# A change to a kernel

A Trainium2 kernel in raw Bass. Each change is traced through the code before it is run; then its result is given, and at the end why.

## The inputs

From the reference program:

~~~python
D_MODEL = 1024
BATCH = 1
SEQ = 512
DEPTH = 1
N_MEM = 256
XATTN_HEADS = 4
XATTN_HEAD_DIM = D_MODEL // XATTN_HEADS
D_FF = 2816
GLA_HEADS = 4
GLA_DK = 64
GLA_DV = 128
GLA_KEY_W = GLA_HEADS * GLA_DK
GLA_VAL_W = GLA_HEADS * GLA_DV
GATE_RANK = 16
GATE_TAU = 16.0
CHUNK = 64
CONV_W = 512
CONV_K = 3
D_MIX = GLA_VAL_W + CONV_W
EPS = 1e-6
IN_SPLITS = (GLA_KEY_W, GLA_KEY_W, GLA_VAL_W, GLA_VAL_W, GATE_RANK, GATE_RANK,
             CONV_W, CONV_W, CONV_W)
D_IN = sum(IN_SPLITS)
DEPTH_2 = 2
N_MIXERS = 2
N_META = 16
N_HEADS = 16
QK_NOPE_DIM = 64
QK_ROPE_DIM = 32
QK_HEAD_DIM = QK_NOPE_DIM + QK_ROPE_DIM
V_HEAD_DIM = 64
Q_LORA_RANK = 384
KV_LORA_RANK = 256
ROPE_THETA = 10000.0
Q_BLOCK = 128
POOL_WINDOWS = (2, 4, 8, 16)
N_POOL_GROUPS = len(POOL_WINDOWS)
POOL_GROUP_DIM = D_MODEL // N_POOL_GROUPS
CONV_WIDTH = 3
NORM_EPS = 1e-6
N_MLA_LAYERS = len(range(0, DEPTH_2, N_MIXERS))
N_POOL_LAYERS = DEPTH_2 - N_MLA_LAYERS
_drawn_inputs = setup_inputs
def setup_inputs(seed=0):
    out = dict(first_inputs(seed))
    for name, value in second_inputs(seed + 1).items():
        if name != "x":
            out[name + "_2"] = value
    return out
def setup_inputs(seed=0):
    import zlib
    import numpy as np
    out = dict(_drawn_inputs(seed))
    spreads = {}
    factors = {'ffn1_norm': 3.031,
     'gla_norm': 5.481,
     'conv_b': 3.444,
     'xattn_norm': 8.0,
     'mem_norm': 7.861,
     'ffn2_norm': 5.431,
     'ffn_conv_b_2': 5.291}
    for name, (base, spread) in spreads.items():
        noise = np.random.default_rng([zlib.crc32(name.encode()), seed]).standard_normal(out[name].shape)
        drawn = base * np.exp(spread * noise) if base else spread * noise
        out[name] = __import__('jax').numpy.asarray(drawn.astype(out[name].dtype))
    for name, factor in factors.items():
        out[name] = (out[name] * factor).astype(out[name].dtype)
    return out
~~~

## The kernel

This version passes the check below. Parts that the changes do not touch are left out, as marked.

~~~python
from contextlib import ExitStack
import numpy as np
import concourse.bass as bass
from concourse import mybir
F32 = mybir.dt.float32
F32R = mybir.dt.float32r
U32 = mybir.dt.uint32
ALU = mybir.AluOpType
ACT = mybir.ActivationFunctionType
AX = mybir.AxisListType
P = 128
D = 1024
KD = D // P
S1 = 512
META = 16
S2 = S1 + META
CW = S2 // 2
F = 2816
FT = F // P
# ... lines 20 to 23 left out
GH, GDK, GDV, CHUNK = 4, 64, 128, 64
NCH = S1 // CHUNK
MH, NOPE, ROPE, VD = 16, 64, 32, 64
# ... lines 27 to 29 left out
RAW, SPLIT = 4, 2
SLOT = 8 * P
NEG = -float(2 ** 127)
C_ID, C_ONE, C_MF, C_MB, C_NEG, C_NEGM, C_DUP, C_ROPE, C_COR, C_RST = 0, 128, 256, 384, 512, 640, 656, 784, 1312, 1376
C_END = 1888
# ... lines 35 to 70 left out
class Signal:
    def __init__(self, sem):
        self.sem = sem
        self.order = {}
        self.done = 0
    def declare(self, *keys):
        for k in keys:
            assert k not in self.order, k
            self.order[k] = len(self.order) + 1
    def at(self, key):
        return self.order[key]
    def inc(self, ins, key):
        self.done += 1
        assert self.order[key] == self.done, (key, self.done)
        ins.then_inc(self.sem, 1)
    def wait(self, eng, key):
        eng.wait_ge(self.sem, self.order[key])
class Unit:
    def __init__(self, kt, cols, src, form=None):
        self.kt, self.cols, self.src, self.form = kt, cols, src, form
        self.raw_cols = cols // P * (NOPE + ROPE) if form == "rotary" else cols
class Loop:
    def __init__(self, count, units):
        assert len(units) == 4
        self.count, self.units = count, units
# ... lines 96 to 99 left out
def program(nc, ctx, A, out):
    def sb(name, shape, dt=F32, scope=ctx):
        return scope.enter_context(nc.sbuf_tensor(name, shape, dt))
    def sem(name):
        return ctx.enter_context(nc.semaphore(name))
    X = sb("X", [P, KD, S2])
    XHI = sb("XHI", [P, KD, S2], F32R)
    XLO = sb("XLO", [P, KD, S2], F32R)
    raw = sb("raw", [P, RAW, SLOT])
    w_hi = sb("w_hi", [P, SPLIT, SLOT], F32R)
    w_lo = sb("w_lo", [P, SPLIT, SLOT], F32R)
    const = sb("const", [P, C_END])
# ... lines 112 to 118 left out
    ident = const[:, C_ID:C_ID + P]
    ones = const[:, C_ONE:C_ONE + P]
    def column(name, index, tile, n=1):
        for g, group in enumerate(GROUP_ROWS):
            at = 0
# ... lines 124 to 134 left out
    M = sb("M", [P, KD, S2], scope=ffn_scope)
# ... lines 136 to 178 left out
    m_sd = sb("m_sd", [P, MEM + 2], scope=xat)
    m_rn = sb("m_rn", [P, MEM + 2], scope=xat)
    m_rt = sb("m_rt", [P, MEM + 2], scope=xat)
    xk = sb("xk", [P, KD, MEM], scope=xat)
    xv = sb("xv", [P, 2, D], scope=xat)
    xq = sb("xq", [P, KD, S1], scope=xat)
    xp = sb("xp", [P, 3, MEM], scope=xat)
    xpt = sb("xpt", [P, 2, 2, S1], scope=xat)
# ... lines 187 to 194 stand in the diff
    ckv_hi = sb("ckv_hi", [P, 2, S2], F32R, mla)
    ckv_lo = sb("ckv_lo", [P, 2, S2], F32R, mla)
# ... lines 197 to 203 stand in the diff
    mst = sb("mst", [P, 16, 5, 3], scope=mla)
    mla.close()
    pool_scope = ExitStack()
    sb("M_place_pool", [P, KD, S2], scope=pool_scope)
    pa = sb("pa", [P, KD, S2 + 16], scope=pool_scope)
    pb = sb("pb", [P, 2, S2 + 16], scope=pool_scope)
    pc = sb("pc", [P, 2, S2 + 16], scope=pool_scope)
# ... lines 211 to 217 left out
    PS = [ctx.enter_context(nc.psum_tensor(f"PS{i}", [P, 2, 512], F32)) for i in range(4)]
    raw_loaded = [sem(f"raw_loaded{s}") for s in range(RAW)]
    hi_done = sem("hi_done")
    lo_done = sem("lo_done")
    unit_summed = sem("unit_summed")
    unit_read = sem("unit_read")
# ... lines 224 to 249 left out
    x_ready = Signal(sem("x_ready"))
    cols_ready = sem("cols_ready")
    turned = Signal(sem("turned"))
    pe_mix = Signal(sem("pe_mix"))
    act_mix = Signal(sem("act_mix"))
    dve_mix = Signal(sem("dve_mix"))
    pe_x = Signal(sem("pe_x"))
# ... lines 257 to 262 stand in the diff
    def tiled(w, kt, c0, width):
        return w[0:kt * P, c0:c0 + width].rearrange("(k p) m -> p k m", p=P)
    def by_tile(w, k0, kt):
        return w[k0 * P:(k0 + kt) * P, :].rearrange("(k p) (f m) -> p k f m", p=P, m=P)
    def ffn_units(wg, wu, wd, u_tile0):
        segs = []
        gv, uv = by_tile(wg, 0, KD), by_tile(wu, 0, KD)
# ... lines 270 to 278 left out
    def straight(view, kt, width=P, form=None):
        return Unit(kt, width, lambda i, v=view: v, form)
# ... lines 281 to 302 left out
    VH = 4
# ... lines 304 to 354 left out
    def sp_unit(sp, n, it, u):
        if n >= RAW or not (isinstance(it, int) and it == 0):
            sp.wait_ge(lo_done, later(n, it, 1 - RAW))
# ... lines 358 to 373 left out
    def pool_unit(pool, n, it, u):
# ... lines 375 to 378 left out
        ins.then_inc(lo_done, 1)
    def act_hi(act, n, it, u):
        act.wait_ge(raw_loaded[n % RAW], 16 * (n // RAW + 1) if isinstance(it, int) and it == 0
                    else 16 * it + 16 * (n // RAW + 1))
        if n >= SPLIT or not (isinstance(it, int) and it == 0):
            act.wait_ge(unit_summed, later(n, it, 1 - SPLIT))
        for d, r, _ in hi_lo_pieces(n, u, w_hi):
# ... lines 386 to 388 left out
    def hi_to(act, n):
        while hi_next[0] <= min(n, NUNITS - 1):
            act_hi(act, hi_next[0], 0, FLAT[hi_next[0]])
            hi_next[0] += 1
    def psv(pair, blk):
        return PS[pair][:, 0, :] if blk == 1 else PS[pair][:, :, 0:CW]
# ... lines 395 to 406 left out
    def pe_unit(pe, n, it, u, ahi, alo, outs, ready=None, cols0=0, signal=True, wait=True):
        if wait:
            if n >= 4 or not (isinstance(it, int) and it == 0):
                pe.wait_ge(unit_read, later(n, it, -3))
            pe.wait_ge(lo_done, later(n, it, 1))
        s = n % SPLIT
        for k in range(u.kt):
            if ready:
                ready(k)
            c0 = k * u.cols + cols0
            wh, wl = w_hi[:, s, c0:c0 + P], w_lo[:, s, c0:c0 + P]
# ... lines 418 to 423 left out
        if signal:
            ins.then_inc(unit_summed, 1)
    def outs_of(pair, blk):
        return [(PS[pair][:, c, 0:w], c0, w) for c, c0, w in chunks(blk)]
# ... lines 428 to 430 left out
        for ps, c, w in outs_of(pair, blk):
# ... lines 432 to 435 left out
        for ps, c, w in outs_of(pair, blk):
# ... lines 437 to 448 left out
    def step_link(eng, sm):
        n = [0]
        def link(ins):
            n[0] += 1
            ins.then_inc(sm, 1)
            eng.wait_ge(sm, n[0])
        return link
    block = ctx.enter_context(nc.Block())
    S_FFN1, S_MIX, S_XAT, S_FFN2, S_FIN, S_MLA, S_MLAP, S_CF0, S_CF0P, S_POOL, S_POOLP, S_CF1, S_CF1P = range(13)
# ... lines 458 to 487 left out
    def dve_acc(dve, s, m, j, w):
        dve.wait_ge(sq_done, m + (KD * s + 1))
        if static(m) and m == 0:
            nc.vector.tensor_copy(acc[:, 0:w], sq[:, 0, 0:w]).then_inc(acc_done, 1)
        else:
            dve.wait_ge(acc_done, m + KD * s)
            nc.vector.tensor_tensor(acc[:, 0:w], acc[:, 0:w], sq[:, j % 2, 0:w], ALU.add).then_inc(acc_done, 1)
# ... lines 495 to 504 left out
        return nc.scalar.activation(dst, dst, ACT.Exp, scale=-0.5)
    def newton(link, r, v, t, s, last=None):
# ... lines 507 to 509 left out
    def dve_norm(dve, link, s, pair, blk, rc=0):
# ... lines 511 to 517 left out
        nc.vector.tensor_scalar(sv(ms[:, 0:w], blk), psv(pair, blk), 1.0 / D, EPS, ALU.mult, ALU.add).then_inc(norm_ms, 1)
# ... lines 519 to 530 left out
    def act_start(act):
        for g, group in enumerate(GROUP_ROWS):
            at = 0
            for name, index, n in group:
# ... lines 535 to 537 left out
                act.dma_start(rows[at:at + n, g, :], v.rearrange("(f p) -> f p", p=P)).then_inc(rows_in, 16)
# ... lines 539 to 619 left out
    def act_ffn(act, name, blk, inv, s, after):
# ... lines 621 to 623 left out
        for pi, (f0, nt) in enumerate(PARTS):
# ... lines 625 to 631 left out
            def up(it, n=n, pi=pi, f0=f0, count=count):
                for a in range(2):
# ... lines 634 to 638 left out
                    if blk == 2:
                        f = (f0 + a) + 2 * it
                        nc.scalar.activation(g_conv[:, :], g_buf[:, 2:], ACT.Identity, scale=tap(inv - 2, 2, f),
                                             bias=tap(inv - 2, 3, f)).then_inc(conv_tap, 1)
# ... lines 643 to 730 left out
    def dve_post(dve, link, i, s, n, gain, d_next=None, g_next=None):
# ... lines 732 to 778 left out
        at = c // 2
# ... lines 780 to 783 left out
        def unit(j, ready=None):
# ... lines 785 to 895 left out
        for at, k in enumerate(MIXO_ORDER):
# ... lines 897 to 913 left out
        link = lambda ins: act_link(act, ins)
# ... lines 915 to 995 left out
    def dve_mixer(dve, link):
# ... lines 997 to 1046 left out
        dve.wait_ge(unit_summed, n + 9)
# ... lines 1048 to 1053 left out
        def states(i):
# ... lines 1055 to 1057 left out
            for at, c in enumerate(order):
                for a in range(2):
                    p0 = GDK * a
# ... lines 1061 to 1098 left out
        pe_mix.wait(dve, ("kt", 3))
# ... lines 1100 to 1113 left out
        def lower(h):
            src = o_gla[:, h % 2, :] if h < 4 else cv[:, h - 4, :]
            dve.wait_ge(x_hi, KD * D_MIXO + MIXO_ORDER.index(h) + 1)
            nc.vector.tensor_tensor(lo(h, 1), src, hi(h, 1).bitcast(F32), ALU.subtract).then_inc(x_lo, 1)
        def normed(h):
# ... lines 1119 to 1122 left out
            if h >= 2:
                dve.wait_ge(x_lo, KD * D_MIXO + MIXO_ORDER.index(h - 2) + 1)
# ... lines 1125 to 1147 left out
    def pe_xat(pe):
# ... lines 1149 to 1170 left out
        for j in range(KD):
            m = n + KD + j
            pe.wait_ge(lo_done, m + 1)
            s, hf = m % SPLIT, j // 4
            for kk in range(2):
                k = 2 * (j % 4) + kk
                wh, wl = w_hi[:, s, kk * 512:(kk + 1) * 512], w_lo[:, s, kk * 512:(kk + 1) * 512]
# ... lines 1178 to 1182 left out
            ins.then_inc(unit_summed, 1)
# ... lines 1184 to 1194 left out
        def score(i):
            h, t = i // 4, i % 4
            if i >= 3:
                act_x.wait(pe, ("p", i - 3))
            for kk in range(2):
                ins = nc.tensor.matmul(XS[i % 3], xq[:, 2 * h + kk, t * P:(t + 1) * P], xk[:, 2 * h + kk, :],
                                       start=(kk == 0), stop=(kk == 1))
            pe_x.inc(ins, ("s", i))
        def turn(i):
            dve_x.wait(pe, ("pn", i))
            if i:
                act_x.wait(pe, ("tc", i - 1))
            for mt in range(2):
                ins = nc.tensor.transpose(XT[:, mt * P:(mt + 1) * P], xp[:, i % 3, mt * P:(mt + 1) * P], ident)
            pe_x.inc(ins, ("t", i))
        def values(h):
            act_x.wait(pe, ("tc", 4 * h + 3))
            if h >= 2:
                pe.wait_ge(x_lo, KD * D_XATO + 2 * (h - 2) + 2)
            for dt in range(2):
                for mt in range(2):
                    ins = nc.tensor.matmul(PS[2 + h % 2][:, dt, :], xv[:, mt, h * XHD + dt * P:h * XHD + (dt + 1) * P],
                                           xpt[:, h % 2, mt, :], start=(mt == 0), stop=(mt == 1))
            pe_x.inc(ins, ("pv", h))
# ... lines 1219 to 1230 left out
    def act_xat(act):
# ... lines 1232 to 1251 left out
        def probs(i):
            dve_x.wait(act, ("max", i))
            if i >= 3:
                pe_x.wait(act, ("t", i - 3))
            act_x.inc(nc.scalar.activation(xp[:, i % 3, :], XS[i % 3], ACT.Exp, bias=xst[:, i, 0:1],
                                           accum_out=xst[:, i, 1:2]), ("p", i))
        def turned_copy(i):
            h, t = i // 4, i % 4
            pe_x.wait(act, ("t", i))
            if h >= 2:
                pe_x.wait(act, ("pv", h - 2))
            act_x.inc(nc.scalar.activation(xpt[:, h % 2, :, t * P:(t + 1) * P], XT.rearrange("p (m q) -> p m q", m=2),
                                           ACT.Copy), ("tc", i))
        def upper(h):
            pe_x.wait(act, ("pv", h))
            for dt in range(2):
                nc.scalar.activation(hi(2 * h + dt, 1), PS[2 + h % 2][:, dt, :], ACT.Copy).then_inc(x_hi, 1)
# ... lines 1269 to 1279 left out
    def dve_xat(dve, link):
# ... lines 1281 to 1296 left out
        for j in range(KD):
            dve.wait_ge(unit_summed, n + j + 1)
            nc.vector.tensor_tensor(xk[:, j, :], PS[(n + j) % 4][:, 0, 0:MEM], m_rn[:, 0:MEM], ALU.mult).then_inc(unit_read, 1)
        for hf in range(2):
            dve.wait_ge(unit_summed, n + KD + 4 * hf + 4)
# ... lines 1302 to 1308 left out
        for j in range(KD):
            dve.wait_ge(unit_summed, n + j + 1)
# ... lines 1311 to 1313 left out
        def maximum(i):
            pe_x.wait(dve, ("s", i))
            dve_x.inc(nc.vector.tensor_reduce(xst[:, i, 0:1], XS[i % 3], AX.X, ALU.max, negate=True), ("max", i))
        def scaled(i):
            act_x.wait(dve, ("p", i))
            link(nc.vector.reciprocal(xst[:, i, 2:3], xst[:, i, 1:2]))
            dve_x.inc(nc.vector.tensor_scalar(xp[:, i % 3, :], xp[:, i % 3, :], xst[:, i, 2:3], None, ALU.mult), ("pn", i))
        def lower(h):
            for dt in range(2):
                dve.wait_ge(x_hi, KD * D_XATO + 2 * h + dt + 1)
                nc.vector.tensor_tensor(lo(2 * h + dt, 1), PS[2 + h % 2][:, dt, :], hi(2 * h + dt, 1).bitcast(F32),
                                        ALU.subtract).then_inc(x_lo, 1)
# ... lines 1326 to 1339 left out
    def act_fin(act):
        act_sqrt(act, S_FIN, S1)
        for k in range(KD):
            x_ready.wait(act, ("fin", k))
            act_split(act, D_MLA, k, k, 2, G_PRE[0])
            act_square(act, S_MLA, k, k, X[:, k, :], S2)
    def dve_fin(dve, link):
        dve_norm(dve, link, S_FIN, (PHASE["ffn2"] + 68) % 4, 1)
        for k in range(KD + 1):
            if k < KD:
                x_ready.inc(nc.vector.scalar_tensor_tensor(xt(k, 1), xt(k, 1), G_FIN(k), rn[:, 0:S1], ALU.mult, ALU.mult),
# ... lines 1351 to 1405 stand in the diff
        return ckv_hi[:, t - 3, :], ckv_lo[:, t - 3, :], column("mla_kv_norm_2", 0, t - 3), r_kv, t - 3
    def two(ap):
# ... lines 1408 to 1417 stand in the diff
        for j in range(1, 6):
            if j == 3:
                pe.wait_ge(norm_ms, S_MLA + 1)
            pe_unit(pe, n + j, 0, FLAT[n + j], lambda k: hi(k, 2), lambda k: lo(k, 2), outs_of((n + j) % 4, 2))
        n += 6
        pe.wait_ge(unit_read, n)
        dve_m.wait(pe, ("cacc", 4))
        for pair, src in ((0, acc), (1, r_kv)):
            for ps, c, w in outs_of(pair, 2):
                nc.tensor.matmul(ps, ones, src[:, c:c + w], start=True, stop=True)
        for j in range(5):
            ins = nc.tensor.matmul(PS[2][:, 0, j:j + 1], r_kv[:, TOK0[j]:TOK0[j] + P], ones[:, 0:1], start=True, stop=True)
        pe_m.inc(ins, "sums")
        dve_m.wait(pe, "kr")
# ... lines 1432 to 1539 stand in the diff
        act_sqrt(act, S_MLA, S2)
        for t in range(5):
            hi_to(act, n + t + 2)
            act.wait_ge(unit_read, n + t + 1)
            h, _, g, _, _ = latent(t)
            act_m.inc(nc.scalar.activation(h, cq[:, t % 3, :], ACT.Identity, scale=g), ("chi", t))
            if t >= 2:
                dve_m.wait(act, ("cacc", t - 2))
            act_m.inc(nc.scalar.activation(sq[:, t % 2, 0:S2], cq[:, t % 3, :], ACT.Square), ("csq", t))
        hi_to(act, n + 7)
        dve_m.wait(act, "qms")
        act_m.inc(act_rsqrt(act, sd[:, 0:S2], ms[:, 0:S2]), "qsd")
# ... lines 1552 to 1595 stand in the diff
            act_square(act, S_MLAP, m, m, M[:, m, :], S2)
    def dve_mla(dve, link):
        n = PHASE["mla"]
        dve_norm(dve, link, S_MLA, (n + 3) % 4, 2)
        R = rn[:, 0:S2]
        for t in range(5):
            dve.wait_ge(unit_summed, n + t + 1)
            if t >= 3:
                act_m.wait(dve, ("csq", t - 3))
            nc.vector.tensor_tensor(two(cq[:, t % 3, :]), psv((n + t) % 4, 2), two(R), ALU.mult).then_inc(unit_read, 1)
            h, l, g, a, at = latent(t)
            act_m.wait(dve, ("chi", t))
            dve_m.inc(nc.vector.scalar_tensor_tensor(l, cq[:, t % 3, :], g, h.bitcast(F32), ALU.mult, ALU.subtract), ("clo", t))
            act_m.wait(dve, ("csq", t))
            if at == 0:
                dve_m.inc(nc.vector.tensor_copy(a[:, 0:S2], sq[:, t % 2, 0:S2]), ("cacc", t))
            else:
                dve_m.wait(dve, ("cacc", t - 1))
                dve_m.inc(nc.vector.tensor_tensor(a[:, 0:S2], a[:, 0:S2], sq[:, t % 2, 0:S2], ALU.add), ("cacc", t))
        dve.wait_ge(unit_summed, n + 6)
        rope = const[:, C_ROPE:C_ROPE + S2]
        nc.vector.tensor_tensor(two(q4[:, 0, :]), psv((n + 5) % 4, 2), two(R), ALU.mult).then_inc(unit_read, 1)
        dve.wait_ge(unit_read, n + 6)
        dve_m.inc(nc.vector.tensor_tensor(q4[:, 1, :], q4[:, 0, :], rope, ALU.mult), "kr")
        pe_m.wait(dve, "sums")
        dve_m.inc(nc.vector.tensor_scalar(two(ms[:, 0:S2]), psv(0, 2), 1.0 / QL, EPS, ALU.mult, ALU.add), "qms")
        link(nc.vector.tensor_scalar(two(kv_ms[:, 0:S2]), psv(1, 2), 1.0 / KVL, EPS, ALU.mult, ALU.add))
# ... lines 1623 to 1629 stand in the diff
        act_m.wait(dve, "qsd")
        newton(link, rn[:, 0:S2], ms[:, 0:S2], rt[:, 0:S2], sd[:, 0:S2])
        dve_m.inc(nc.vector.scalar_tensor_tensor(ct[:, :], rope, MLA_SCALE, rn[:, 0:S2], ALU.mult, ALU.mult), "ct")
        act_m.wait(dve, "kvsd")
        w = S2 + 5
        newton(link, r_kv[:, 0:w], kv_ms, rt[:, 0:w], kv_sd, lambda ins: dve_m.inc(ins, "rkv"))
        dve_m.wait(dve, "rkv")
# ... lines 1637 to 1671 stand in the diff
        def lower(h):
            p0 = VD * (h % 2)
            for i, (c0, c1, src) in enumerate(((0, 400, PS[3][p0:p0 + VD, 0, 0:400]), (400, S2, PS[3][p0:p0 + VD, 1, 0:P]))):
# ... lines 1675 to 1689 stand in the diff
    pool_evac.declare(*range(0, KD, 2))
    def pool_out(eng, m):
        if m % 2:
            eng.wait_ge(unit_read, PHASE["pool"] + m // 2 + 1)
        else:
            pool_evac.wait(eng, m)
    SUMS = 3
    def pe_pool(pe):
# ... lines 1698 to 1701 left out
        for g in range(4):
            pe.wait_ge(lo_done, n + g + 1)
# ... lines 1704 to 1706 left out
            for mt in range(2):
# ... lines 1708 to 1710 left out
                for k in range(2):
                    c0 = k * 256 + mt * P
                    wh, wl = w_hi[:, s, c0:c0 + P], w_lo[:, s, c0:c0 + P]
# ... lines 1714 to 1716 left out
            ins.then_inc(unit_summed, 1)
# ... lines 1718 to 1724 left out
    def act_pool(act):
# ... lines 1726 to 1730 left out
        for g in range(4):
            pool_mixed.wait(act, g)
            for k in range(2):
                nc.scalar.activation(hi(2 * g + k, 2), mixed[:, 2 * g + k, :], ACT.Copy).then_inc(x_hi, 1)
# ... lines 1735 to 1739 left out
    def window_sums(add, a, dst, win):
        src, span, turn = a, 1, 0
        while span < win:
            to, lo_ = dst[turn], 2 * span - 1
            add(to[:, :, lo_:], src[:, :, lo_:], src[:, :, lo_ - span:S2 + 16 - span])
            src, span, turn = to, 2 * span, 1 - turn
# ... lines 1746 to 1757 left out
    def dve_pool(dve, link):
# ... lines 1759 to 1763 left out
        def evacuate(g):
            dve.wait_ge(unit_summed, n + g + 1)
# ... lines 1766 to 1774 left out
        for g, win in enumerate(WINDOWS):
            if g < 3:
                link(normed(2 * g))
                link(normed(2 * g + 1))
                src = window_sums(lambda to, a, b: link(nc.vector.tensor_tensor(to, a, b, ALU.add)), group_in(g), (pb, pc), win)
# ... lines 1780 to 1795 left out
    def _(sp):
        sp.dma_start(const[:, :], A["const"]).then_inc(const_in, 16)
        for t in range(S1 // P):
            sp.dma_start(x_in[:, t, :], A["x"][0, t * P:(t + 1) * P, :]).then_inc(x_loaded, 16)
        for _ in walk(sp, sp_unit):
# ... lines 1801 to 1806 left out
    def _(pool):
        after = {PHASE[name] + 1: i for i, name in enumerate(("cffn0", "pool", "cffn1"))}
# ... lines 1809 to 1814 left out
        for _ in walk(pool, step):
# ... lines 1816 to 1818 left out
    def _(act):
# ... lines 1820 to 1836 left out
    def _(pe):
# ... lines 1838 to 1852 left out
    def _(dve):
        link = step_link(dve, dve_step)
# ... lines 1855 to 1882 left out
        a = constant_tile() if name == "const" else np.ascontiguousarray(inputs[name])
# ... lines 1884 to 1889 left out
~~~

## The check

Each version is built for the chip and then run in the instruction-level simulator with its race detector on. The run must end, and the outputs must be finite and agree with the reference within bounds. A version can fail by a data race, a semaphore race, a deadlock, NaN or inf, wrong values, a read of memory that it has not written, or a refusal by the build. The simulator fills memory that was never written with NaN and refuses most reads of bytes that still belong to an earlier tile. The race detector takes semaphore waits and drains, with what follows from them, as order. Queue order serves between TensorE's matmuls and transposes, except in the row-tile case below; on another engine it does not order a compute instruction's write after an earlier compute instruction's read, whatever the distance. It also counts as data races, when nothing orders them, two engines on one PSUM bank and 32-partition quadrant, reads included; two matmuls from different row tiles of one tiling mode into one bank and quadrant; and two Pool instructions in which different Q7 cores both read or both write the same 16 partitions, the cores being counted from each operand's start partition. A wait on an engine's compute instruction covers its earlier compute instructions. Most reads of SBUF or PSUM bytes last written under another tensor's name are refused, padding included.

## Change 1, to the kernel above

~~~diff
--- before.py
+++ after.py
@@ -187,8 +187,8 @@
     xst = sb("xst", [P, 16, 4], scope=xat)
     xat.close()
     mla = ExitStack()
-    v4 = sb("v4", [P, 5, 4 * VD], scope=mla)
-    sb("M_place_mla", [P, KD * S2 - 5 * 4 * VD], scope=mla)
+    v4 = sb("v4", [P, 2, 5, 4 * VD], scope=mla)
+    sb("M_place_mla", [P, KD * S2 - 2 * 5 * 4 * VD], scope=mla)
     cq = sb("cq", [P, 3, S2], scope=mla)
     cq_hi = sb("cq_hi", [P, 3, S2], F32R, mla)
     cq_lo = sb("cq_lo", [P, 3, S2], F32R, mla)
@@ -197,7 +197,7 @@
     ct = sb("ct", [P, S2], scope=mla)
     r_kv = sb("r_kv", [P, S2 + 8], scope=mla)
     q4 = sb("q4", [P, 4, S2], scope=mla)
-    k4 = sb("k4", [P, 4, S2], scope=mla)
+    k8 = sb("k8", [P, 8, S2], scope=mla)
     pr = sb("pr", [P, 2, 1360], scope=mla)
     pt = sb("pt", [P, 2, 5, P], scope=mla)
     mask_r = sb("mask_r", [P, 2, P], F32R, mla)
@@ -257,6 +257,8 @@
     act_x = Signal(sem("act_x"))
     dve_x = Signal(sem("dve_x"))
     pe_m = Signal(sem("pe_m"))
+    job_summed = Signal(sem("job_summed"))
+    job_read = Signal(sem("job_read"))
     act_m = Signal(sem("act_m"))
     dve_m = Signal(sem("dve_m"))
     out_ready = sem("out_ready")
@@ -1351,55 +1353,85 @@
                             ("fin", k))
             if k:
                 dve_split(dve, D_MLA, k - 1, 2, G_PRE[0])
-    ITEMS = (4, 3, 0, 2, 1)
+    ITEMS = (4, 2, 1, 3, 0)
     KEYS = {j: META + P * j for j in range(5)}
     QROW = {j: max(META + P * (j - 1), 0) for j in range(5)}
     TOK0 = {j: max(META + P * (j - 1), 0) for j in range(5)}
     OFF = {}
     for j in ITEMS:
         OFF[j] = sum(KEYS[i] for i in ITEMS[:ITEMS.index(j)])
-    PLACE = {3: PS[1][:, 0, 0:400], 0: PS[1][:, 0, 400:416], 2: PS[1][:, 1, 0:272], 1: PS[1][:, 1, 272:416]}
-    GROUPS = ((4,), (3, 0), (2, 1))
+    WIDE = PS[0][:, :, :].rearrange("p b c -> p (b c)")
+    PLACE = {4: WIDE[:, 0:528], 2: WIDE[:, 528:800], 1: WIDE[:, 800:944], 3: PS[1][:, 0, 0:400], 0: PS[1][:, 0, 400:416]}
+    GROUPS = ((4, 2, 1), (3, 0))
+    SEQ = [(h, j) for h in range(MH) for j in ITEMS]
+    NI = len(ITEMS)
     def group_of(j):
         return [g for g in GROUPS if j in g][0]
-    def seq(p):
-        return [(2 * p + a, j) for a in range(2) for j in ITEMS]
-    def pe_pair_order(p):
-        o = [("s", 2 * p, j) for j in ITEMS]
-        items = seq(p)
-        for x, it in enumerate(items):
-            o.append(("t",) + it)
-            if x in (0, 2, 4):
-                o += [("s", 2 * p + 1, j) for j in GROUPS[x // 2]]
+    class Job:
+        def __init__(self, unit, kind, at, last):
+            self.unit, self.kind, self.at, self.last = unit, kind, at, last
+    def kv_jobs(t):
+        at = [("k", (a, c)) for a in range(2) for c in range(2)] + [("v", (0, 1)), ("v", (2, 3)), ("v", (4,))]
+        return [Job(3 * t, kind, (t,) + x if kind == "k" else (t, x), i == len(at) - 1) for i, (kind, x) in enumerate(at)]
+    def q_jobs(p):
+        return [Job(3 * (p // 2) + 1 + p % 2, "q", (p, a, c), a == 1 and c == 1) for a in range(2) for c in range(2)]
+    FIRST_JOBS = kv_jobs(0) + q_jobs(0)
+    JOB_AT = {}
+    for t in range(MH // 4):
+        beside = q_jobs(2 * t + 1) + (kv_jobs(t + 1) + q_jobs(2 * t + 2) if t + 1 < MH // 4 else [])
+        for i, job in enumerate(beside):
+            JOB_AT[4 * NI * t + i] = job
+    JOBS = FIRST_JOBS + [JOB_AT[x] for x in sorted(JOB_AT)]
+    job_summed.declare(*[(j.kind, j.at) for j in JOBS if not j.last])
+    job_read.declare(*[(j.kind, j.at) for j in JOBS if not j.last])
+    JOB_BANKS = [PS[1][:, 1, :], PS[2][:, 0, :], PS[2][:, 1, :], PS[3][:, 0, :], PS[3][:, 1, :], PS[0][:, 0, :], PS[0][:, 1, :],
+                 PS[1][:, 0, :]]
+    def job_bank(job):
+        at = JOBS.index(job)
+        return JOB_BANKS[at % len(JOB_BANKS)] if at < len(FIRST_JOBS) else JOB_BANKS[0]
+    def job_wait(eng, job, n, signal, unit_signal):
+        if job.last:
+            eng.wait_ge(unit_signal, n + job.unit + 1)
+        else:
+            signal.wait(eng, (job.kind, job.at))
+    def pe_mla_order():
+        o = [("s", 0, j) for j in ITEMS]
+        for x, (h, j) in enumerate(SEQ):
+            o.append(("t", h, j))
+            if h + 1 < MH and j == 1:
+                o += [("s", h + 1, i) for i in GROUPS[0]]
+            if h + 1 < MH and j == 0:
+                o += [("s", h + 1, i) for i in GROUPS[1]]
             if x:
-                o.append(("pv",) + items[x - 1])
-        return o + [("pv",) + items[-1]]
-    def act_pair_order(p):
-        items = seq(p)
-        o = [("p",) + items[0], ("p",) + items[1]]
-        for x, it in enumerate(items):
-            if x + 2 < len(items):
-                o.append(("p",) + items[x + 2])
-            o += [("tc0",) + it, ("tc",) + it] if it[1] else [("tc",) + it]
-            if x == 6:
-                o += [("oh", 2 * p, 0), ("oh", 2 * p, 1)]
-        return o + [("oh", 2 * p + 1, 0), ("oh", 2 * p + 1, 1)]
-    def dve_pair_order(p):
-        items = seq(p)
-        o = ([("kn", p, i) for i in range(4)] if 2 * p % VH == 0 else []) + [("q", p), ("max",) + items[0], ("max",) + items[1]]
-        for x, it in enumerate(items):
-            if x + 2 < len(items):
-                o.append(("max",) + items[x + 2])
-            o.append(("pn",) + it)
-            if x == 7:
-                o += [("ol", 2 * p, 0), ("ol", 2 * p, 1)]
-        return o + [("ol", 2 * p + 1, 0), ("ol", 2 * p + 1, 1)]
-    NP_ = MH // 2
-    pe_m.declare("sums", "dup", *[x for p in range(NP_) for x in pe_pair_order(p)])
-    act_m.declare(*[(a, t) for t in range(5) for a in ("chi", "csq")], "qsd", "kvsd",
-                  *[x for p in range(NP_) for x in act_pair_order(p)])
+                o.append(("pv",) + SEQ[x - 1])
+        return o + [("pv",) + SEQ[-1]]
+    PROBS_AT = {4: (), 2: ((0, 3), (0, 0)), 1: (), 3: ((1, 4),), 0: ((1, 2), (1, 1))}
+    def act_mla_order():
+        o = [("p", 0, j) for j in GROUPS[0]]
+        for x, (h, j) in enumerate(SEQ):
+            o += [("p", h + d, i) for d, i in PROBS_AT[j] if h + d < MH]
+            o += [("tc0", h, j), ("tc", h, j)] if j else [("tc", h, j)]
+            if h and j == 2:
+                o += [("oh", h - 1, 0), ("oh", h - 1, 1)]
+        return o + [("oh", MH - 1, 0), ("oh", MH - 1, 1)]
+    def maxima_at(h, j):
+        if j == 4:
+            return [(h, i) for i in GROUPS[1]]
+        if j == 3 and h + 1 < MH:
+            return [(h + 1, i) for i in GROUPS[0]]
+        return []
+    def dve_mla_order():
+        o = [("max", 0, j) for j in GROUPS[0]]
+        for x, (h, j) in enumerate(SEQ):
+            o.append(("pn", h, j))
+            o += [("max",) + it for it in maxima_at(h, j)]
+            if h and j == 1:
+                o += [("ol", h - 1, 0), ("ol", h - 1, 1)]
+        return o + [("ol", MH - 1, 0), ("ol", MH - 1, 1)]
+    pe_m.declare("sums", "dup", *pe_mla_order())
+    act_m.declare(*[(a, t) for t in range(5) for a in ("chi", "csq")], "qsd", "kvsd", "krope", *act_mla_order())
     dve_m.declare(*[(a, t) for t in range(5) for a in ("clo", "cacc")], "kr", "qms", "kvms", "krope", "ct", "rkv", "masks",
-                  *[x for p in range(NP_) for x in dve_pair_order(p)])
+                  *dve_mla_order())
     def latent(t):
         if t < 3:
             return cq_hi[:, t, :], cq_lo[:, t, :], column("mla_q_norm_2", 0, t), acc, t
@@ -1408,10 +1440,6 @@
         return ap.rearrange("p (c w) -> p c w", c=2)
     flat_cq = cq[:, :, :].rearrange("p t w -> p (t w)")
     kv_ms, kv_sd = flat_cq[:, 0:S2 + 5], flat_cq[:, S2 + 6:2 * S2 + 11]
-    def pair_unit(p):
-        return 3 * (p // 2) + 1 + p % 2
-    VBANK = [PS[1][:, 0, 0:256], PS[1][:, 0, 256:512], PS[1][:, 1, 0:256], PS[1][:, 1, 256:512], PS[2][:, 0, 0:256]]
-    KPAIR = (0, 3)
     def pe_mla(pe):
         n = PHASE["mla"]
         pe_first_unit(pe, n, S_MLA, D_MLA, 2, n)
@@ -1432,108 +1460,101 @@
         for ps, c, w in outs_of(3, 2):
             ins = nc.tensor.matmul(ps, const[NOPE:, C_DUP:C_DUP + P], q4[NOPE:, 1, c:c + w], start=True, stop=True)
         pe_m.inc(ins, "dup")
-        dve_m.wait(pe, "ct")
+        dve_m.wait(pe, "kvms")
+        act_m.wait(pe, "krope")
+        for job in FIRST_JOBS:
+            pe_job(pe, n, job)
         dve_m.wait(pe, "masks")
-        for p in range(NP_):
-            pe_pair(pe, p, n + pair_unit(p))
-        n += pair_unit(NP_ - 1) + 1
+        for j in ITEMS:
+            pe_score(pe, n, 0, j)
+        for x, (h, j) in enumerate(SEQ):
+            pe_turn(pe, x)
+            if h + 1 < MH and j == GROUPS[0][-1]:
+                for i in GROUPS[0]:
+                    pe_score(pe, n, h + 1, i)
+            if h + 1 < MH and j == GROUPS[1][-1]:
+                for i in GROUPS[1]:
+                    pe_score(pe, n, h + 1, i)
+            if x:
+                pe_values(pe, x - 1)
+            if x in JOB_AT:
+                pe_job(pe, n, JOB_AT[x])
+        pe_values(pe, len(SEQ) - 1)
+        n += 3 * MH // 4
         dve_m.wait(pe, ("ol", MH - 1, 1))
         for j in range(KD):
             pe_unit(pe, n + j, 0, FLAT[n + j], lambda k: hi(k, 2), lambda k: lo(k, 2), outs_of((n + j) % 4, 2))
-    def pe_pair(pe, p, n):
-        last = 2 * p - 1
-        if p:
-            for j in ITEMS:
-                act_m.wait(pe, ("p", last, j))
-        if 2 * p % VH == 0:
-            m = n - 1
-            if p:
-                act_m.wait(pe, ("tc", last, ITEMS[-1]))
-                dve_m.wait(pe, ("ol", last, 1))
-            pe.wait_ge(lo_done, m + 1)
-            s = m % SPLIT
-            for a in range(2):
-                for k in range(2):
-                    c0 = k * 2 * P + a * P
-                    wh, wl = w_hi[:, s, c0:c0 + P], w_lo[:, s, c0:c0 + P]
-                    for w, x, st, sp_ in ((wh, ckv_hi, k == 0, False), (wh, ckv_lo, False, False), (wl, ckv_hi, False, k == 1)):
-                        for ps, c, cw in outs_of(KPAIR[a], 2):
-                            nc.tensor.matmul(ps, w, x[:, k, c:c + cw], start=st, stop=sp_)
-            for j in range(5):
+    def pe_job(pe, n, job):
+        at = JOBS.index(job)
+        before = at - (len(JOB_BANKS) if at < len(FIRST_JOBS) else 1)
+        if before >= 0:
+            job_wait(pe, JOBS[before], n, job_read, unit_read)
+        m = n + job.unit
+        pe.wait_ge(lo_done, m + 1)
+        s, bank = m % SPLIT, job_bank(job)
+        if job.kind == "v":
+            for i, j in enumerate(job.at[1]):
                 for k in range(2):
                     c0 = (2 + k) * 2 * P
                     wh, wl = w_hi[:, s, c0:c0 + 2 * P], w_lo[:, s, c0:c0 + 2 * P]
                     for w, x, st, sp_ in ((wh, ckv_hi, k == 0, False), (wl, ckv_hi, False, False), (wh, ckv_lo, False, k == 1)):
-                        ins = nc.tensor.matmul(VBANK[j], x[:, k, TOK0[j]:TOK0[j] + P], w, start=st, stop=sp_)
+                        ins = nc.tensor.matmul(bank[:, i * 256:(i + 1) * 256], x[:, k, TOK0[j]:TOK0[j] + P], w, start=st, stop=sp_)
+        else:
+            _, a, c = job.at
+            x_hi_, x_lo_, kt = (cq_hi, cq_lo, 3) if job.kind == "q" else (ckv_hi, ckv_lo, 2)
+            for k in range(kt):
+                c0 = (2 * k + a) * P
+                wh, wl = w_hi[:, s, c0:c0 + P], w_lo[:, s, c0:c0 + P]
+                for w, x, st, sp_ in ((wh, x_hi_, k == 0, False), (wh, x_lo_, False, False), (wl, x_hi_, False, k == kt - 1)):
+                    ins = nc.tensor.matmul(bank[:, 0:CW], w, x[:, k, c * CW:(c + 1) * CW], start=st, stop=sp_)
+        if job.last:
             ins.then_inc(unit_summed, 1)
-        if p:
-            act_m.wait(pe, ("tc", last, ITEMS[-1]))
-            dve_m.wait(pe, ("ol", last, 1))
-        pe.wait_ge(unit_read, n)
-        pe.wait_ge(lo_done, n + 1)
-        s = n % SPLIT
-        for a in range(2):
-            for k in range(3):
-                c0 = (2 * k + a) * P
-                h, l = w_hi[:, s, c0:c0 + P], w_lo[:, s, c0:c0 + P]
-                for w, x, st, sp_ in ((h, cq_hi, k == 0, False), (h, cq_lo, False, False), (l, cq_hi, False, k == 2)):
-                    for ps, c, cw in outs_of(2 + a, 2):
-                        ins = nc.tensor.matmul(ps, w, x[:, k, c:c + cw], start=st, stop=sp_)
-        ins.then_inc(unit_summed, 1)
-        pe.wait_ge(unit_read, n + 1)
-        def score(h, j):
-            slot = h % 4
-            q = q4[:, slot, QROW[j]:QROW[j] + P]
-            if h % 2:
-                for i in group_of(j):
-                    act_m.wait(pe, ("p", h - 1, i))
-            if j == 4:
-                for c in range(2):
-                    nc.tensor.matmul(PS[0][:, c, 0:CW], q, k4[:, slot, c * CW:(c + 1) * CW], start=True, stop=(c == 0))
-                dst = PS[0][:, 1, CW - P:CW]
-            else:
-                nc.tensor.matmul(PLACE[j], q, k4[:, slot, 0:KEYS[j]], start=True, stop=False)
-                dst = PLACE[j] if j == 0 else PLACE[j][:, KEYS[j] - P:KEYS[j]]
-            if j:
-                ins = nc.tensor.matmul(dst, mask_r[:, 0, :], mask_r[:, 1, :], start=False, stop=True)
-            else:
-                ins = nc.tensor.matmul(dst, ident, const[:, C_NEGM:C_NEGM + META], start=False, stop=True)
-            pe_m.inc(ins, ("s", h, j))
-        items = seq(p)
-        def turn(x):
-            h, j = items[x]
-            dve_m.wait(pe, ("pn", h, j))
-            if x:
-                act_m.wait(pe, ("tc",) + items[x - 1])
-            for i in range(1, j + 1):
-                k0 = OFF[j] + TOK0[i]
-                nc.tensor.transpose(PS[2][:, 0, (i - 1) * P:i * P], pr[:, h % 2, k0:k0 + P], ident)
-            pe_m.inc(nc.tensor.transpose(PS[2][0:META, 1, 0:P], pr[:, h % 2, OFF[j]:OFF[j] + META], ident), ("t", h, j))
-        def values(x):
-            h, j = items[x]
-            act_m.wait(pe, ("tc", h, j))
-            p0 = VD * (h % 2)
-            nq = META if j == 0 else P
-            dst = PS[3][p0:p0 + VD, 1, 0:P] if j == 4 else PS[3][p0:p0 + VD, 0, TOK0[j]:TOK0[j] + nq]
-            for i in range(j + 1):
-                kk = META if i == 0 else P
-                ins = nc.tensor.matmul(dst, v4[0:kk, i, h % VH * VD:(h % VH + 1) * VD], pt[0:kk, x % 2, i, 0:nq], start=(i == 0),
-                                       stop=(i == j))
-            pe_m.inc(ins, ("pv", h, j))
-        for j in ITEMS:
-            score(2 * p, j)
-        for x in range(len(items)):
-            turn(x)
-            if x in (0, 2, 4):
-                for j in GROUPS[x // 2]:
-                    score(2 * p + 1, j)
-            if x:
-                values(x - 1)
-        values(len(items) - 1)
+        else:
+            job_summed.inc(ins, (job.kind, job.at))
+    def pe_score(pe, n, h, j):
+        q, k = q4[:, h % 4, QROW[j]:QROW[j] + P], k8[:, h % 8, 0:KEYS[j]]
+        if j == GROUPS[0][0]:
+            pe.wait_ge(unit_read, n + q_jobs(h // 2)[0].unit + 1)
+        if h:
+            for i in group_of(j):
+                act_m.wait(pe, ("p", h - 1, i))
+        dst, m0, m1 = PLACE[j], mask_r[:, 0, :], mask_r[:, 1, :]
+        if j == 4:
+            nc.tensor.matmul(dst[:, 0:512], q, k[:, 0:512], start=True, stop=False)
+            nc.tensor.matmul(dst[:, 512:], q, k[:, 512:], start=True, stop=False)
+            edge = 512 - (KEYS[4] - P)
+            nc.tensor.matmul(dst[:, 512 - edge:512], m0, m1[:, 0:edge], start=False, stop=True)
+            ins = nc.tensor.matmul(dst[:, 512:], m0, m1[:, edge:], start=False, stop=True)
+        else:
+            nc.tensor.matmul(dst, q, k, start=True, stop=False)
+            w = min(P, KEYS[j])
+            ins = nc.tensor.matmul(dst[:, KEYS[j] - w:], m0, m1[:, 0:w], start=False, stop=True)
+        pe_m.inc(ins, ("s", h, j))
+    def pe_turn(pe, x):
+        h, j = SEQ[x]
+        dve_m.wait(pe, ("pn", h, j))
+        if x:
+            act_m.wait(pe, ("tc",) + SEQ[x - 1])
+        for i in range(1, j + 1):
+            k0 = OFF[j] + TOK0[i]
+            nc.tensor.transpose(PS[2][:, 0, (i - 1) * P:i * P], pr[:, h % 2, k0:k0 + P], ident)
+        pe_m.inc(nc.tensor.transpose(PS[2][0:META, 1, 0:P], pr[:, h % 2, OFF[j]:OFF[j] + META], ident), ("t", h, j))
+    def pe_values(pe, x):
+        h, j = SEQ[x]
+        if j == ITEMS[0] and h >= 2:
+            dve_m.wait(pe, ("ol", h - 2, 1))
+        act_m.wait(pe, ("tc", h, j))
+        p0 = VD * (h % 2)
+        nq = META if j == 0 else P
+        dst = PS[3][p0:p0 + VD, 1, 0:P] if j == 4 else PS[3][p0:p0 + VD, 0, TOK0[j]:TOK0[j] + nq]
+        for i in range(j + 1):
+            kk = META if i == 0 else P
+            ins = nc.tensor.matmul(dst, v4[0:kk, h // 4 % 2, i, h % 4 * VD:(h % 4 + 1) * VD], pt[0:kk, x % 2, i, 0:nq],
+                                   start=(i == 0), stop=(i == j))
+        pe_m.inc(ins, ("pv", h, j))
     def prob(h, j):
         return pr[:, h % 2, OFF[j]:OFF[j] + KEYS[j]]
-    def scores_of(j):
-        return PS[0][:, :, 0:CW] if j == 4 else PLACE[j]
+    HI_AT = {6: 4, 13: 5, 17: 6}
     def act_mla(act):
         n = PHASE["mla"]
         hi_to(act, n + 2)
@@ -1552,44 +1573,49 @@
         dve_m.wait(act, "kvms")
         act_m.inc(act_rsqrt(act, kv_sd, kv_ms), "kvsd")
         n += 6
-        for p in range(NP_):
-            hi_to(act, n + pair_unit(p) + 2)
-            items = seq(p)
-            def probs(x):
-                h, j = items[x]
-                dve_m.wait(act, ("max", h, group_of(j)[-1]))
-                if h >= 2:
-                    pe_m.wait(act, ("t", h - 2, j))
-                d = two(prob(h, j)) if j == 4 else prob(h, j)
-                act_m.inc(nc.scalar.activation(d, scores_of(j), ACT.Exp, bias=mst[:, h, j, 0:1], accum_out=mst[:, h, j, 1:2]),
-                          ("p", h, j))
-            def turned_copy(x):
-                h, j = items[x]
-                pe_m.wait(act, ("t", h, j))
-                if x >= 2:
-                    pe_m.wait(act, ("pv",) + items[x - 2])
-                nq = P if j else META
-                ins = nc.scalar.activation(pt[0:META, x % 2, 0, 0:nq], PS[2][0:META, 1, 0:nq], ACT.Copy)
-                if j:
-                    act_m.inc(ins, ("tc0", h, j))
-                    ins = nc.scalar.activation(pt[:, x % 2, 1:j + 1, :], PS[2][:, 0, 0:j * P].rearrange("p (i q) -> p i q", q=P),
-                                               ACT.Copy)
-                act_m.inc(ins, ("tc", h, j))
-            def upper(h):
-                p0 = VD * (h % 2)
-                pe_m.wait(act, ("pv", h, ITEMS[-1]))
-                act_m.inc(nc.scalar.activation(XHI[p0:p0 + VD, h // 2, 0:400], PS[3][p0:p0 + VD, 0, 0:400], ACT.Copy), ("oh", h, 0))
-                act_m.inc(nc.scalar.activation(XHI[p0:p0 + VD, h // 2, 400:S2], PS[3][p0:p0 + VD, 1, 0:P], ACT.Copy), ("oh", h, 1))
-            probs(0)
-            probs(1)
-            for x in range(len(items)):
-                if x + 2 < len(items):
-                    probs(x + 2)
-                turned_copy(x)
-                if x == 6:
-                    upper(2 * p)
-            upper(2 * p + 1)
-        n += pair_unit(NP_ - 1) + 1
+        hi_to(act, n + 1)
+        dve_m.wait(act, "krope")
+        for i in range(4, 8):
+            ins = nc.scalar.activation(two(k8[NOPE:, i, :]), PS[3][NOPE:, :, 0:CW], ACT.Copy)
+        act_m.inc(ins, "krope")
+        hi_to(act, n + 3)
+        def probs(h, j):
+            dve_m.wait(act, ("max", h, group_of(j)[-1]))
+            if h >= 2:
+                pe_m.wait(act, ("t", h - 2, j))
+            act_m.inc(nc.scalar.activation(prob(h, j), PLACE[j], ACT.Exp, bias=mst[:, h, j, 0:1], accum_out=mst[:, h, j, 1:2]),
+                      ("p", h, j))
+        def turned_copy(x):
+            h, j = SEQ[x]
+            pe_m.wait(act, ("t", h, j))
+            if x >= 2:
+                pe_m.wait(act, ("pv",) + SEQ[x - 2])
+            nq = P if j else META
+            ins = nc.scalar.activation(pt[0:META, x % 2, 0, 0:nq], PS[2][0:META, 1, 0:nq], ACT.Copy)
+            if j:
+                act_m.inc(ins, ("tc0", h, j))
+                ins = nc.scalar.activation(pt[:, x % 2, 1:j + 1, :], PS[2][:, 0, 0:j * P].rearrange("p (i q) -> p i q", q=P),
+                                           ACT.Copy)
+            act_m.inc(ins, ("tc", h, j))
+        def upper(h):
+            p0 = VD * (h % 2)
+            pe_m.wait(act, ("pv", h, ITEMS[-1]))
+            act_m.inc(nc.scalar.activation(XHI[p0:p0 + VD, h // 2, 0:400], PS[3][p0:p0 + VD, 0, 0:400], ACT.Copy), ("oh", h, 0))
+            act_m.inc(nc.scalar.activation(XHI[p0:p0 + VD, h // 2, 400:S2], PS[3][p0:p0 + VD, 1, 0:P], ACT.Copy), ("oh", h, 1))
+        for j in GROUPS[0]:
+            probs(0, j)
+        for x, (h, j) in enumerate(SEQ):
+            t, i = x // (4 * NI), x % (4 * NI)
+            if i in HI_AT:
+                hi_to(act, n + min(3 * t + HI_AT[i], 3 * MH // 4 + 1))
+            for d, jj in PROBS_AT[j]:
+                if h + d < MH:
+                    probs(h + d, jj)
+            turned_copy(x)
+            if h and j == 2:
+                upper(h - 1)
+        upper(MH - 1)
+        n += 3 * MH // 4
         for m in range(KD):
             hi_to(act, n + m + 2)
             act.wait_ge(unit_read, n + m + 1)
@@ -1623,7 +1649,7 @@
         dve_m.inc(nc.vector.tensor_scalar(kv_ms[:, S2:S2 + 5], PS[2][:, 0, 0:5], 1.0 / KVL, EPS, ALU.mult, ALU.add), "kvms")
         pe_m.wait(dve, "dup")
         for i in range(4):
-            ins = nc.vector.tensor_copy(two(k4[NOPE:, i, :]), PS[3][NOPE:, :, 0:CW])
+            ins = nc.vector.tensor_copy(two(k8[NOPE:, i, :]), PS[3][NOPE:, :, 0:CW])
             if i < 3:
                 link(ins)
         dve_m.inc(ins, "krope")
@@ -1637,35 +1663,12 @@
         link(nc.vector.tensor_copy(mask_r[:, 0, :], ident))
         dve_m.inc(nc.vector.tensor_copy(mask_r[:, 1, :], const[:, C_NEG:C_NEG + P]), "masks")
         n += 6
-        for p in range(NP_):
-            dve_pair(dve, link, p, n + pair_unit(p))
-        n += pair_unit(NP_ - 1) + 1
-        for m in range(KD):
-            dve.wait_ge(unit_summed, n + m + 1)
-            nc.vector.tensor_copy(two(M[:, m, :]), psv((n + m) % 4, 2)).then_inc(unit_read, 1)
-            dve_acc(dve, S_MLAP, m, m, S2)
-    def dve_pair(dve, link, p, n):
-        if 2 * p % VH == 0:
-            dve.wait_ge(unit_summed, n)
-            for i in range(4):
-                p0 = NOPE * (i % 2)
-                dve_m.inc(nc.vector.tensor_tensor(two(k4[0:NOPE, i, :]), PS[KPAIR[i // 2]][p0:p0 + NOPE, :, 0:CW],
-                                                  two(r_kv[p0:p0 + NOPE, 0:S2]), ALU.mult), ("kn", p, i))
-            link(nc.vector.tensor_scalar(v4[0:META, 0, :], VBANK[0][0:META, :], r_kv[0:META, S2:S2 + 1], None, ALU.mult))
-            for j in range(1, 5):
-                ins = nc.vector.tensor_scalar(v4[:, j, :], VBANK[j], r_kv[:, S2 + j:S2 + j + 1], None, ALU.mult)
-            ins.then_inc(unit_read, 1)
-        dve.wait_ge(unit_summed, n + 1)
-        dve_m.inc(nc.vector.tensor_tensor(two(q4[:, (2 * p) % 4, :]), psv(2, 2), two(ct[:, :]), ALU.mult), ("q", p))
-        nc.vector.tensor_tensor(two(q4[:, (2 * p + 1) % 4, :]), psv(3, 2), two(ct[:, :]), ALU.mult).then_inc(unit_read, 1)
-        items = seq(p)
-        def maximum(x):
-            h, j = items[x]
+        for job in FIRST_JOBS:
+            dve_job(dve, n, job)
+        def maximum(h, j):
             pe_m.wait(dve, ("s", h, group_of(j)[-1]))
-            dve_m.inc(nc.vector.tensor_reduce(mst[:, h, j, 0:1], scores_of(j), AX.XY if j == 4 else AX.X, ALU.max, negate=True),
-                      ("max", h, j))
-        def scaled(x):
-            h, j = items[x]
+            dve_m.inc(nc.vector.tensor_reduce(mst[:, h, j, 0:1], PLACE[j], AX.X, ALU.max, negate=True), ("max", h, j))
+        def scaled(h, j):
             act_m.wait(dve, ("p", h, j))
             link(nc.vector.reciprocal(mst[:, h, j, 2:3], mst[:, h, j, 1:2]))
             dve_m.inc(nc.vector.tensor_scalar(prob(h, j), prob(h, j), mst[:, h, j, 2:3], None, ALU.mult), ("pn", h, j))
@@ -1675,15 +1678,46 @@
                 act_m.wait(dve, ("oh", h, i))
                 dve_m.inc(nc.vector.tensor_tensor(XLO[p0:p0 + VD, h // 2, c0:c1], src, XHI[p0:p0 + VD, h // 2, c0:c1].bitcast(F32),
                                                   ALU.subtract), ("ol", h, i))
-        maximum(0)
-        maximum(1)
-        for x in range(len(items)):
-            if x + 2 < len(items):
-                maximum(x + 2)
-            scaled(x)
-            if x == 7:
-                lower(2 * p)
-        lower(2 * p + 1)
+        for j in GROUPS[0]:
+            maximum(0, j)
+        for x, (h, j) in enumerate(SEQ):
+            scaled(h, j)
+            for it in maxima_at(h, j):
+                maximum(*it)
+            if x - 1 in JOB_AT:
+                dve_job(dve, n, JOB_AT[x - 1])
+            if h and j == 1:
+                lower(h - 1)
+        lower(MH - 1)
+        n += 3 * MH // 4
+        for m in range(KD):
+            dve.wait_ge(unit_summed, n + m + 1)
+            nc.vector.tensor_copy(two(M[:, m, :]), psv((n + m) % 4, 2)).then_inc(unit_read, 1)
+            dve_acc(dve, S_MLAP, m, m, S2)
+    def dve_job(dve, n, job):
+        job_wait(dve, job, n, job_summed, unit_summed)
+        bank, r = job_bank(job), []
+        if job.kind == "q":
+            p, a, c = job.at
+            cols_ = slice(c * CW, (c + 1) * CW)
+            r.append(nc.vector.tensor_tensor(q4[:, (2 * p + a) % 4, cols_], bank[:, 0:CW], ct[:, cols_], ALU.mult))
+        elif job.kind == "k":
+            t, a, c = job.at
+            cols_ = slice(c * CW, (c + 1) * CW)
+            for i in range(2):
+                p0 = NOPE * i
+                r.append(nc.vector.tensor_tensor(k8[0:NOPE, (4 * t + 2 * a + i) % 8, cols_], bank[p0:p0 + NOPE, 0:CW],
+                                                 r_kv[p0:p0 + NOPE, cols_], ALU.mult))
+        else:
+            t, tiles = job.at
+            for i, j in enumerate(tiles):
+                rows_ = META if j == 0 else P
+                r.append(nc.vector.tensor_scalar(v4[0:rows_, t % 2, j, :], bank[0:rows_, i * 256:(i + 1) * 256],
+                                                 r_kv[0:rows_, S2 + j:S2 + j + 1], None, ALU.mult))
+        if job.last:
+            r[-1].then_inc(unit_read, 1)
+        else:
+            job_read.inc(r[-1], (job.kind, job.at))
     pool_mixed = Signal(sem("pool_mixed"))
     pool_evac = Signal(sem("pool_evac"))
     pool_mixed.declare(*range(4))
~~~

### Trace

1. The hunks, in order.
 - Buffers: `v4` becomes [P,2,5,256] and `M_place_mla` shrinks by the same amount. `k4` (4 slots) becomes `k8` (8 slots).
 - New signals `job_summed` and `job_read`.
 - Tables: item order (4,2,1,3,0); scores in `WIDE` (both PS[0] banks) and PS[1] bank 0; jobs, `JOB_BANKS`, new declares.
 - `pair_unit`, `VBANK`, `KPAIR` are deleted.
 - PE: `pe_pair` becomes `pe_job`, `pe_score`, `pe_turn`, `pe_values`. The "ct" wait becomes "kvms" plus ACT's "krope".
 - ACT: "krope" copies, `HI_AT`, one flat loop.
 - DVE: `dve_pair` becomes `dve_job` and one flat loop.

2. Space. `v4` plus its filler still total KD*S2, so the M region keeps its size. `k8` adds 4*528*4 = 8448 bytes. The visible MLA scope is 16896 + 19008 + 8448 + 2112 + 2144 + 8448 + 16896 + 10880 + 5120 + 1024 + 960 = 91936 bytes. The visible global tensors are 50688 + 16384 + 16384 + 7552 = 91008. Together they make 182944 against about 212992. Lines 112 to 118 are left out, so the total cannot be formed; 30048 bytes remain for the statistics buffers.

3. Is every score address legal? `PLACE[4]` is 0:528: 512 columns in bank 0, 16 in bank 1. Items 2 and 1 take 528:800 and 800:944, both inside bank 1. `pe_score` splits item 4 at 512. `edge` is 512-400 = 112, so mask columns 0:112 land on 400:512 and 112:128 on 512:528. Each matmul stays in one bank. Item 2's `start=True` clears the bank 1 bits only after item 4's mask matmul, and nothing adds to item 4 again.

4. Item 0 now uses `m1[:, 0:16]` from `C_NEG` instead of `C_NEGM`. Does the mask stay right? Query rows 0 to 15 against keys 0 to 15 need the causal corner, the same triangle that item 1 applies with keys 16+c against queries 16+r. Rows from 16 up are dropped by `nq = META` in `pe_values`. The constant's construction is left out; the printed use is consistent.

5. First jobs: 7 kv plus 4 q = 11, on 8 banks. Job 0 takes PS[1] bank 1, 1 and 2 take PS[2], 3 and 4 PS[3], 5 and 6 PS[0], 7 PS[1] bank 0; 8, 9, 10 reuse the banks of 0, 1, 2 after waiting for those reads. Are earlier readers finished? PS[0], PS[1] and PS[2] are read by DVE up to "kvms"; PS[3] by DVE's and then ACT's "krope", where ACT waits `dve_m.wait(act, "krope")`. PE waits on ACT's "krope", which follows all of them. The two engines do not share PS[3] at one time.

6. Who writes `k8`'s rope rows? Slots 0:4 come from DVE, 4:8 from ACT, ordered before PE by that wait. Rows 0:64 come from kv jobs. `pe_score` waits `unit_read >= n + q unit + 1`; DVE's kv reads precede its q reads, so both operands are written. For h = 0 this is n+2, also covering the bank reads of jobs 5, 6 and 7 before scores, and of jobs 1 to 4, 9 and 10 before turns and values.

7. DVE's jobs read `ct` and `r_kv`, written on the same engine. The Trainium skill's Vector page says queue order does not make such a read safe. `dve_m.wait(dve, "rkv")` comes after "ct" and before the jobs, so it covers both.

8. Steady jobs. For t = 0, x = 0..3 hold q pair 1, 4..10 kv 1, 11..14 q pair 2; t = 3 has only x = 60..63. All use PS[1] bank 1. PE's job waits for the previous job's read; DVE's `dve_job` at iteration x+1 waits for the sum. Job 11 waits for job 10, which is after job 8 in DVE order. Bank 1 of PS[1] is never a score bank.

9. Slot reuse. q pair 2 (heads 4, 5) overwrites q4 slots 0, 1 after its sums at x = 11..14; heads 0 and 1 were scored by x = 4, so the PE wait covers those reads. kv 2 writes k8 slots 0..3 and v4 half 0 from x = 24; head 3's last values are issued at x = 20. Both are covered by `job_summed`.

10. PS[0] reuse. Scores of h+1 group 0 wait for p(h) of items 4, 2, 1; each probability waits for the group's last maximum, so ACT does not read a bank DVE is reading. Group (3,0) repeats this on PS[1] bank 0. PS[3]: values of h use partitions 64*(h%2), while ACT and DVE evacuate h-1 from the other quadrants. `("ol", h-2, 1)` guards the same half.

11. Does the wait graph close? DVE at (h,3) wants s(h+1,1), issued by PE at (h,1) after p(h,1), which ACT issued during head h-1. ACT at (h,3) wants max(h+1,1), which DVE produces right after pn(h,3). ACT at (h,2) wants max(h,0), produced at DVE (h,4). DVE's job at x waits PE's job x-1, behind values x-2 and tc x-2; each predecessor is earlier. For h+1 = 4, PE at x = 17 wants q pair 2, read at DVE iteration 15. No cycle.

12. Weight staging. At i = 6 unit 3t+4 needs 3t+2 summed (i = 3); at 13, 3t+5 needs 3t+3 (i = 10); at 17, 3t+6 needs 3t+4 (i = 14). For t = 3, i = 6 reaches n+13, needing unit 11, summed at x = 63 while ACT is at 66. The initial `hi_to(act, n + 3)` needs units n and n+1, whose jobs depend only on the preceding krope. This closes.

13. Declared orders. PE: t, scores, pv; ACT: p, tc0, tc, oh after item 2; DVE: pn, maxima, ol after item 1. The emission matches at x = 0, x = 7 and x = 79. Job keys are unique and created once in `JOBS`; `JOBS.index` finds each by identity.

14. `probs` writes `pr` half h%2 after t(h-2,j); offsets sum to 1360. `pt` slot x%2 waits pv(x-2). V row tile 0 writes and reads 16 rows. The final projection waits `("ol", 15, 1)`, behind all DVE bank reads; the last tc is waited by `pe_values`.

15. Forecast: no printed line leaves a fault. The riskiest new access is the first jobs' spread over all PSUM banks followed by scores there; `pe.wait_ge(unit_read, n + q_jobs(h // 2)[0].unit + 1)` closes it. The unseen remainder of the SBUF total is the main doubt. The version is expected to pass.

Verdict before the run: it passes the check (chance of passing: 77 in 100).

### Result

The version passed the check.

## Why change 1 passed

A near version deadlocked:

~~~text
DeadlockException: Deadlock detected!
simulate(): machine quiescent with 32 timeline(s) still parked — deadlock:
  core 0 I-12225: parked on SemWait { wait: SyncWait { sync_type: semaphore, id: 146, ant_name: Some("act_m"), wait_mode: sem_ge_imm, wait_value: Some(251), wait_reg: None }, receive_overhead_ns: 29 }
  core 0 I-1709: parked on SemWait { wait: SyncWait { sync_type: semaphore, id: 104, ant_name: Some("hi_done"), wait_mode: sem_ge_imm, wait_value: Some(222), wait_reg: None }, receive_overhead_ns: 35 }
[cut]
~~~

From that version to this one:

~~~diff
--- before.py
+++ after.py
@@ -1608,5 +1608,5 @@
             t, i = x // (4 * NI), x % (4 * NI)
             if i in HI_AT:
-                hi_to(act, n + 3 * t + HI_AT[i])
+                hi_to(act, n + min(3 * t + HI_AT[i], 3 * MH // 4 + 1))
             for d, jj in PROBS_AT[j]:
                 if h + d < MH:
~~~

The easiest place to break was ACT's weight staging in the last quarter of the heads. `act_hi` waits on `unit_summed` before it reuses one of the `SPLIT = 2` weight slots, so staging unit n+m needs unit n+m-2 summed. Attention owns units n to n+11 (`3 * MH // 4` = 12). Unit n+12 is the output projection, and PE issues it only after `dve_m.wait(pe, ("ol", MH - 1, 1))`, which needs ACT to finish its attention loop.

`min(3 * t + HI_AT[i], 3 * MH // 4 + 1)` caps the index at 13, which needs only unit n+11, summed at x = 63. For t = 3 the uncapped values are 13, 14 and 15 at i = 6, 13 and 17. At x = 73, 14 needs unit n+12, so ACT stops inside `hi_to` before that trip's `probs` and `turned_copy`.

The message fits. Counting the `act_m` declaration, 248 entries are done before x = 73; 249 is ("p", 15, 4), 250 ("tc0", 14, 3) and 251 ("tc", 14, 3). I-12225's wait for 251 is therefore likely PE in `pe_turn(74)`. The `hi_done` waiter's code is not printed; ACT's own park is likely in the cut part. The rule comes from the code: no staging wait may depend on work behind the stager's own later output.

On a chip. No chip run of this version is shown, and a pass in the simulator leaves that open.

The trace in hindsight. Step 12 decided it, but incompletely. It checks t = 3 only at i = 6 (n+13, unit 11, x = 63, all correct). Its forms for i = 13 and i = 17, "3t+5" and "3t+6", do not hold for t = 3: the cap gives 13 both times, not 14 and 15. The cap, the line the near version lacks, is never named.

Step 12 also says the first units' jobs "depend only on the preceding krope"; jobs 8, 9 and 10 also wait for DVE's reads of jobs 0, 1 and 2. Those still complete, since "kvsd" is issued earlier.

Steps 2 and 4 rested on left-out lines: the space total and the mask constant. The pass settles both for the build and simulator. The other counts recomputed agree.

To carry over. When weight prefetch is folded into one flat loop, evaluate its index on the last trips and check that the unit whose slot it reuses is not behind output that the prefetching engine has yet to produce.
